# A change to a kernel

A Trainium2 kernel in raw Bass. Each change is traced through the code before it is run; then its result is given, and at the end why.

## The inputs

From the reference program:

~~~python
D_MODEL = 1024
BATCH = 1
SEQ = 256
DEPTH = 1
A_HEADS = 8
A_HEAD_DIM = 128
IDX_HEADS = 8
IDX_DIM = 64
TOPK_MAX = 256
Q_BLOCK = 128
REL_BUCKETS = 32
REL_MAX_DIST = 128
B_HEADS = 8
B_HEAD_DIM = D_MODEL // B_HEADS
B_CHUNK = 64
C_HEADS = 4
C_QK_DIM = 256
C_V_DIM = 512
C_CHUNK = 128
N_GROUPS = 4
EXPERTS_PER_GROUP = 8
N_EXPERTS = N_GROUPS * EXPERTS_PER_GROUP
EXPERT_TOPK = 2
D_EXPERT = 512
EPS = 1e-6
A_WIDTH = A_HEADS * A_HEAD_DIM
B_WIDTH = B_HEADS * B_HEAD_DIM
C_QK_WIDTH = C_HEADS * C_QK_DIM
C_V_WIDTH = C_HEADS * C_V_DIM
IN_SPLITS = (A_WIDTH, A_WIDTH, A_WIDTH, IDX_HEADS * IDX_DIM, IDX_DIM, IDX_HEADS,
             B_WIDTH, B_WIDTH, B_WIDTH, B_WIDTH,
             C_QK_WIDTH, C_QK_WIDTH, C_V_WIDTH, C_V_WIDTH,
             D_MODEL, D_MODEL, D_MODEL)
N_IN = sum(IN_SPLITS)
DEPTH_2 = 2
N_A = DEPTH_2 // 2
N_B = DEPTH_2 - N_A
D_FF = ((8 * D_MODEL // 3 + 127) // 128) * 128
FFN_RES_SCALE = 0.5
D_A = 2 * D_MODEL
CHUNK = 128
SGU_GROUPS = 8
def setup_inputs(seed=0):
    out = dict(first_inputs(seed))
    for name, value in second_inputs(seed + 1).items():
        if name != "x":
            out[name + "_2"] = value
    return out
def setup_inputs(seed=0):
    import zlib
    import numpy as np
    out = dict(_drawn_inputs(seed))
    spreads = {}
    factors = {'norm2_g': 2.765,
     'hgrn_norm_g': 4.145,
     'router_group_b': 64.0,
     'router_expert_b': 8.0,
     'ffn_norm_2': 3.866,
     'mix_norm_2': 3.916,
     'a_ln_g_2': 33.074,
     'a_ln_b_2': 32.238,
     'a_b_s_2': 4.81,
     'kv_norm_2': 20.349,
     'final_norm_2': 8.328}
    for name, (base, spread) in spreads.items():
        noise = np.random.default_rng([zlib.crc32(name.encode()), seed]).standard_normal(out[name].shape)
        drawn = base * np.exp(spread * noise) if base else spread * noise
        out[name] = jnp.asarray(drawn.astype(out[name].dtype))
    for name, factor in factors.items():
        out[name] = (out[name] * factor).astype(out[name].dtype)
    return out
~~~

## The kernel

This version passes the check below. Parts that the changes do not touch are left out, as marked.

~~~python
from contextlib import ExitStack
import numpy as np
import concourse.bass as bass
from concourse import mybir
F32 = mybir.dt.float32
F32R = mybir.dt.float32r
U32 = mybir.dt.uint32
I32 = mybir.dt.int32
ALU = mybir.AluOpType
ACT = mybir.ActivationFunctionType
AX = mybir.AxisListType.X
NR = 5
NH = 4
NQ = 8
EPS = 1e-6
LN_EPS = 1e-5
BIG = 1e30
# ... lines 18 to 22 left out
C_ID, C_ONE, C_J, C_SU, C_SL, C_UI, C_IOTA, C_CM = range(0, 1024, 128)
C_LV = 1024
# ... lines 25 to 28 left out
C_QM, C_RANK = 0, 4
# ... lines 30 to 41 left out
    def wait_ge(self, *key):
        if key not in self.at:
            assert self.dry, key
            return
        s, v = self.at[key]
        if self.past.get(id(s), 0) < v:
            self.past[id(s)] = v
            self.e.wait_ge(s.sem, v)
# ... lines 50 to 67 left out
        self.succ, self.final, self.raw, self.after = None, None, None, None
# ... lines 69 to 75 left out
        self.end, self.name, self.kind = info.get("end", False), info.get("name"), info.get("kind")
        self.width = info.get("width", 512)
        self.after = None
# ... lines 79 to 86 left out
def rv(ap):
    return ap.bitcast(F32R)
def v256(ap):
    return ap.rearrange("p (c n) -> p c n", n=256)
def build(nc, a, out, scr):
    with ExitStack() as ctx:
        base = (nc.sbuf_base + 31) // 32 * 32
        placed = [0]
        def mem(off, n):
            placed[0] += 1
            return nc.alloc_sbuf_tensor_at(f"m{placed[0]}", [128, n], F32, offset=base + 4 * off)[:, :]
        def hl(offh, offl, n):
            return rv(v256(mem(offh, n))), rv(v256(mem(offl, n)))
        bank = [ctx.enter_context(nc.psum_tensor(f"bank{i}", [128, 512], F32)) for i in range(8)]
# ... lines 101 to 110 left out
        slots = {("raw", i): mem(2048 * i, 2048) for i in range(NR)}
# ... lines 112 to 114 left out
        VT = mem(22144, 128)
        V2 = mem(22272, 32)
# ... lines 117 to 130 stand in the diff
        def tiny(n):
            o = top[0]
            top[0] += n
            assert top[0] <= 512
            return small[:, o:o + n]
        plan, G = [], {}
# ... lines 137 to 163 left out
        def plan_gemm2(name, W, kc, cols, evenodd=False):
            G[name] = []
            for g, c in enumerate(cols):
                for k0 in range(0, kc, 8):
                    ld = load(lambda r: r[:, 0:2048].rearrange("p (k n) -> p k n", n=256),
                              W[k0 * 128:(k0 + 8) * 128, c:c + 256].rearrange("(k p) n -> p k n", p=128))
                    for b in range(2):
                        v = ld.raw.rearrange("p (k n) -> p k n", n=256)
                        v = v[:, :, b:256:2] if evenodd else v[:, :, 128 * b:128 * b + 128]
                        G[name].append(Piece(plan, ld, v, 1024, name=name, g=g, b=b, k=k0,
                                             end=k0 + 8 == kc and (kc > 8 or b == 1)))
# ... lines 175 to 183 left out
        def expert_src(e, s):
# ... lines 185 to 191 stand in the diff
                                       for j in range(4)]
# ... lines 193 to 218 left out
        ld = load(lambda r: r[:, 0:576].rearrange("p (k n) -> p k n", n=72),
                  win[:, IK:IK + 72].rearrange("(k p) n -> p k n", p=128))
# ... lines 221 to 248 left out
        ld = load(lambda r: r.rearrange("p (k n) -> p k n", n=256), wkv[:, 0:256].rearrange("(k p) n -> p k n", p=128))
# ... lines 250 to 257 left out
        for p in plan:
            p.before = None
            if p.ada is None:
                p.slot = s % NH
                p.H, p.L = hs[p.slot][:, 0:p.n], ls[p.slot][:, 0:p.n]
# ... lines 263 to 273 stand in the diff
        flag, gw = tiny(1), tiny(8)
        vp, colp, g2p = tiny(24), tiny(16), tiny(8)
        ssq = tiny(4)
        bn, mv = tiny(48), tiny(4)
        ss1, ssr, ssf = tiny(2), tiny(2), [tiny(2) for _ in range(9)]
# ... lines 279 to 299 left out
        mg = mem(33312, 2048)
# ... lines 301 to 304 left out
        obT = hl(24864, 31264, 2048)
# ... lines 306 to 323 stand in the diff
        fin = [rv(mem(28960 + 512 * i, 512)) for i in range(4)]
# ... lines 325 to 360 left out
        rt = {k: tmp2(4) for k in ("g1", "g2", "Gh")}
# ... lines 362 to 403 left out
        where_is = {}
        def tensor(e, w):
            ticks = Ticks()
            holder, turn = {}, {"m": 0, "s": 0}
            def take(which, *key):
                if which in turn:
                    i = 4 * (which == "s") + turn[which] % 4
                    turn[which] += 1
                else:
                    i = which
                if i in holder:
                    w.wait_ge("taken", holder[i])
                holder[i] = key
                where_is[key] = i
                return bank[i]
            def full(ins, *key):
                then_inc(ins, f"full{where_is[key]}", ("full", key))
            def used(ins, p, *keys):
                then_inc(ins, "used", skey(p, "used"),
                         *[("full", k) for k in keys])
            def three(o, s, m, first, last, skip=False):
                e.matmul(o, s[0], m[0], start=first, stop=False, skip_group_check=skip)
                e.matmul(o, s[0], m[1], start=False, stop=False, skip_group_check=skip)
                return e.matmul(o, s[1], m[0], start=False, stop=last, skip_group_check=skip)
            def walk(name):
                for p in G[name]:
                    yield p
                    if p.end:
                        ticks.ended.add(p.name)
                    ticks.tick()
            def parts(p, o, n):
                return rv(p.H)[:, o:o + n], rv(p.L)[:, o:o + n]
# ... lines 436 to 466 left out
            def turn_pair(key, src, c, D=None):
                b = take("s", *key)
                for i in range(4):
                    v = src[:, i % 2, (c + i // 2) * 128:(c + i // 2 + 1) * 128]
                    o = b[:, 128 * i:128 * i + 128]
                    if D is None:
                        ins = e.transpose(o, v, K(C_ID))
                    else:
                        w.wait_ge(("f2" if key[0] == "kv" else key[0]) + "D", i % 2)
                        ins = e.matmul(o, v, D[:, 128 * (i % 2):128 * (i % 2) + 128], start=True, stop=True)
                full(ins, *key)
# ... lines 478 to 593 left out
            def retention():
                for h in range(4):
# ... lines 596 to 609 left out
                    w.wait_ge("taken", ("cd", h))
                    for i in range(2):
# ... lines 612 to 617 left out
                        full(ins, "co", h, i)
# ... lines 619 to 624 stand in the diff
            def slow_turn(name, src, key, chunks):
                w.wait_ge(*key)
                for c in range(0, chunks, 2):
# ... lines 628 to 696 stand in the diff
                                       start=i == 0, stop=i == 1)
# ... lines 698 to 704 left out
# ... lines 705 to 715 stand in the diff
                for i in range(2):
                    c = 2 * (s - 4) + i
                    w.wait_ge("taken", ("et", q))
                    for n in range(2):
                        for j, ld in enumerate(XL["set", q, s]):
                            w.wait_ge("ld", ld.n)
                            ins = e.matmul(b[n][32 * j:32 * j + 32, :], eT[q % 2][:, 128 * c + 32 * j:128 * c + 32 * j + 32],
                                           ld.raw[:, 1024 * i + 512 * n:1024 * i + 512 * n + 512], start=c == 0, stop=c == 3,
                                           skip_group_check=True)
                then_inc(ins, "ex_used", ("exu", q, s), ("full", ("ed", q)))
            def experts():
                for q in range(NQ):
# ... lines 728 to 731 left out
# ... lines 732 to 740 stand in the diff
# ... lines 741 to 747 left out
            def scatter(q):
                for t in range(2):
                    for n in range(2):
                        b = take(4 + n, "ey", q, t, n)
                        w.wait_ge("finL", q, n)
# ... lines 753 to 904 left out
            for p in walk("iw"):
                w.wait_ge(*skey(p, "L"))
# ... lines 907 to 930 left out
            ticks.spawn(slow_turn("ocT", oc.rearrange("p (t n) -> p t n", t=2), ("oc2",), 16))
# ... lines 932 to 938 stand in the diff
            held = dict(holder)
# ... lines 940 to 962 left out
            for p in walk("kk"):
                w.wait_ge(*skey(p, "L"))
# ... lines 965 to 979 left out
        def scalar(e, w):
            ticks = Ticks()
            split = [0]
            def inc(ins, what, *keys):
                then_inc(ins, "act_" + what, *keys)
            def taken(ins, *key, also=()):
                then_inc(ins, f"bank{where_is[key]}_act", ("taken", key), *also)
            def got(*key):
                w.wait_ge("full", key)
                return bank[where_is[key]]
# ... lines 990 to 1000 left out
            def walk(name):
                for p in G[name]:
                    ahead(p)
                    yield p
                    if p.end:
                        ticks.ended.add(p.name)
                    ticks.tick()
# ... lines 1008 to 1046 left out
            def split_high(name, T, src, key):
                w.wait_ge(*key)
                for i in range(2):
                    o = T[0].rearrange("p c n -> p (c n)")[:, 1024 * i:1024 * i + 1024]
                    inc(e.activation(o, src[:, 1024 * i:1024 * i + 1024], ACT.Copy), "split", (name + "H", i))
# ... lines 1052 to 1158 left out
            def branch(name):
                for i in range(4):
                    def ev_gate(p):
# ... lines 1162 to 1166 left out
                        elif name == "C":
# ... lines 1168 to 1185 stand in the diff
                    w.wait_ge("finf", q, n)
                    if q:
                        w.wait_ge("full", ("ey", q - 1, 1, 1))
                    inc(e.activation(fin[2 * n], sg if n else hgx, ACT.Copy), "moe", ("finH", q, n))
# ... lines 1190 to 1199 stand in the diff
                    b = got("et", q)
                    if q > 1:
                        w.wait_ge("exu", q - 2, 5)
                    taken(e.activation(eT[q % 2], b[:, :], ACT.Copy), "et", q)
                    hidden_high(q)
            def overflow():
# ... lines 1206 to 1209 left out
                for ex in range(32):
                    for t in range(2):
                        b = got("og", ex, 0, t)
                        if ex:
                            w.wait_ge("taken", ("og", ex - 1, 1, t))
                        taken(e.activation(osg[t], b[:, :], ACT.Silu), "og", ex, 0, t)
                    for t in range(2):
                        b = got("ot", ex, t)
                        if ex:
                            w.wait_ge("ovu", ex - 1, 5)
# ... lines 1220 to 1363 left out
            ticks.spawn(slow_turn("ocT", ocT, 16))
# ... lines 1365 to 1400 stand in the diff
                w.wait_ge("y", 7, t, 1)
# ... lines 1402 to 1441 left out
        def vector(e, w):
# ... lines 1443 to 1445 left out
            def inc(ins, what, *keys):
                then_inc(ins, "dve_" + what, *keys)
            def taken(ins, *key, also=()):
                then_inc(ins, f"bank{where_is[key]}_dve", ("taken", key), *also)
            def got(*key):
                w.wait_ge("full", key)
                return bank[where_is[key]]
            def then(ins):
                links[0] += 1
                then_inc(ins, "dve_chain", ("chain", links[0]))
                w.wait_ge("chain", links[0])
# ... lines 1457 to 1482 left out
            def walk(name):
                for p in G[name]:
                    ahead(p)
                    yield p
                    if p.end:
                        ticks.ended.add(p.name)
                    ticks.tick()
# ... lines 1490 to 1545 left out
            def split_low(name, T, src):
                for i in range(2):
                    w.wait_ge(name + "H", i)
                    H, L = [z.rearrange("p c n -> p (c n)")[:, 1024 * i:1024 * i + 1024] for z in T]
                    inc(e.tensor_tensor(L, src[:, 1024 * i:1024 * i + 1024], H.bitcast(F32), ALU.subtract), "split",
                        (name + "L", i))
# ... lines 1552 to 1686 left out
                    taken(e.tensor_tensor(A[:, 256:384], b[:, 256:384], dec[:, 0:128], ALU.mult), "cd", h)
# ... lines 1688 to 1697 left out
            def branch(name):
                for i in range(4):
                    def ev_out(p):
# ... lines 1701 to 1706 left out
                        if name == "A":
                            w.wait_ge("ob2")
                            taken(e.tensor_tensor(mg[:, 512 * i:512 * i + 512], s, b[:, :], ALU.mult), *key,
                                  also=[("bs", "A", i), ("mg", "A", i)])
# ... lines 1711 to 1730 stand in the diff
                                            op1=ALU.mult))
                w.wait_ge("colp", 9)
                inc(e.scalar_tensor_tensor(out=g2p, in0=colp[:, 8:16], scalar=1.0, in1=vp[:, 16:24], op0=ALU.add,
                                           op1=ALU.mult), "router", ("g2p",))
                w.wait_ge("router")
                inc(e.tensor_tensor(rWs, rW, cols[:, 16:24].unsqueeze(2).to_broadcast([128, 8, 36]), ALU.mult), "router",
                    ("rWs",))
# ... lines 1738 to 1745 stand in the diff
                s2 = ssq.rearrange("p (t g) -> p t g", g=2)
                inc(e.tensor_reduce(ssr, s2, AX, ALU.add), "route", ("rss",))
# ... lines 1748 to 1750 left out
                w.wait_ge("taken", ("rbias",))
# ... lines 1752 to 1755 left out
                w.wait_ge("taken", ("lg", 1))
# ... lines 1757 to 1771 stand in the diff
                then(ins)
                then(e.tensor_copy(R["m8"][:, :, 0:2], R["E"][:, :, 0:2]))
# ... lines 1774 to 1811 stand in the diff
                                      KX[:, C_QM:C_QM + 4].unsqueeze(1).to_broadcast([128, 8, 4]), ALU.mult), "gw")
                w.wait_ge("taken", ("gw",))
                inc(e.tensor_reduce(gw, R["gm"],
                                    AX, ALU.add), "route", ("gw",))
            def experts():
                w.wait_ge("gt", 11)
# ... lines 1818 to 1823 stand in the diff
                    w.wait_ge("sg", q)
                    w.wait_ge("gw")
                    if q:
                        w.wait_ge("full", ("et", q - 1))
                        w.wait_ge("finL", q - 1, 1)
# ... lines 1829 to 1981 left out
            taken(e.tensor_copy(V2[:, 8:17], b[:, 128:137]), "rows", also=[("vt",)])
# ... lines 1983 to 2049 left out
            ticks.spawn(slow_turn("ocT", ocT, 16))
# ... lines 2051 to 2067 stand in the diff
            when(e, w, overflow)
# ... lines 2069 to 2108 left out
        def gpsimd(e, w):
            ticks = Ticks()
            def inc(ins, what, *keys):
                then_inc(ins, "pool_" + what, *keys)
# ... lines 2113 to 2194 left out
                        inc(e.tensor_tensor(m, m, gs[name][:, o:o + n], ALU.add), "mg", ("mg", name, i, b), ("bs", name, i))
# ... lines 2196 to 2240 left out
            run("cv")
# ... lines 2242 to 2254 stand in the diff
            run("zu")
# ... lines 2256 to 2264 left out
        def sync(e, w):
            split = [0]
            fetched = set()
            def fetch(ld):
                if ld.prev:
                    w.wait_ge(*(ld.prev.release or skey(ld.prev.final, "L")))
                then_inc(e.dma_start(ld.dst(ld.raw), ld.src), f"ld_{ld.slot[0]}{ld.slot[1]}", ("ld", ld.n), by=16)
                fetched.add(ld.n)
            def ahead(p):
                while split[0] < reach(p):
                    q = plan[split[0]]
                    split[0] += 1
                    if q.load.final is q and q.load.succ and q.load.succ.n not in fetched:
                        fetch(q.load.succ)
# ... lines 2279 to 2282 left out
            def first(kind, n):
                return next(ld for ld in loads if ld.slot == (kind, n))
            def branch(name):
                for i in range(4):
# ... lines 2287 to 2289 left out
                    if g in (4, 10) and q:
                        kind = g // 2
                        if kind == 2:
                            w.wait_ge(*skey(G["Aw3"][-1], "used"))
                        else:
                            w.wait_ge("full", ("ocT", 7))
                        then_inc(e.dma_start(gt1 if kind == 2 else gt2, a["ada_b"][0][kind * 1024:(kind + 1) * 1024]
                                             .partition_broadcast(128)), f"gt_in{kind}", ("gt_b", kind), by=16)
                    if name == "C":
# ... lines 2299 to 2304 stand in the diff
                    for s in range(6):
# ... lines 2306 to 2312 left out
            then_inc(e.dma_start(KX, a["consts"][:, C_N:]), "consts_in", ("consts",), by=16)
# ... lines 2314 to 2330 left out
            for g in range(4):
# ... lines 2332 to 2337 stand in the diff
                for s in range(6):
# ... lines 2339 to 2345 left out
            w.wait_ge("exu", 7, 5)
# ... lines 2347 to 2391 left out
    parts = [f(p == j), f(1.0), f(p + j == 127), f(p < j), f(p > j), f(p <= j), f(j), f(np.where(j <= p, 0.0, -BIG))]
# ... lines 2393 to 2395 left out
    lg = np.log(1.0 - 2.0 ** (-5.0 - np.arange(4)))
# ... lines 2397 to 2405 left out
    return np.ascontiguousarray(np.concatenate(parts, axis=1).astype(np.float32))
# ... lines 2407 to 2433 left out
~~~

## The check

Each version is built for the chip and then run in the instruction-level simulator with its race detector on. The run must end, and the outputs must be finite and agree with the reference within bounds. A version can fail by a data race, a semaphore race, a deadlock, NaN or inf, wrong values, a read of memory that it has not written, or a refusal by the build. The simulator fills memory that was never written with NaN and refuses most reads of bytes that still belong to an earlier tile.

## Change 1, to the kernel above

~~~diff
--- before.py
+++ after.py
@@ -117,14 +117,15 @@
         x = mem(22304, 2048).rearrange("p (t n) -> p t n", t=2)
         small = mem(24352, 512)
         KX = mem(53120, 36)
-        ex_slots = [("ex", i) for i in range(13)]
         for i, o in enumerate((31264, 24864, 44576, 48688)):
             slots["ex", i] = mem(o, 2048)
             slots["over", i] = mem(o, 2048)
-        for i in range(5):
-            ex_slots[4 + i] = ("raw", i)
+        slots["ex", 4] = mem(18432 + C_LV, 2048)
         for i in range(4):
-            slots["ex", 9 + i] = mem(10240 + 2048 * i, 2048)
+            slots["ex", 5 + i] = mem(10240 + 2048 * i, 2048)
+        for i in range(3):
+            slots["pre", i] = mem(37408 + 2048 * i, 2048)
+        ex_ring = [("ex", i) for i in range(5)] + [("raw", i) for i in range(5)] + [("ex", i) for i in range(5, 9)]
         def K(c, n=128):
             return KC[:, c:c + n]
         top = [0]
@@ -185,7 +186,8 @@
             W = a[("expert_w_gate", "expert_w_up", "expert_w_down")[s // 2]][0, e]
             return W.rearrange("(p h k) n -> p h (k n)", p=128, h=2)[:, s % 2, :]
         def plan_experts():
-            order = ex_slots * 14 + [("raw", i) for i in range(5)] + [("ex", i) for i in (9, 0, 1, 2, 3)]
+            order = ex_ring[:5] + [("pre", i) for i in range(3)] + ex_ring[5:] + ex_ring * 12
+            order += ex_ring[:5] + [("raw", 3), ("raw", 4)]
             for q in range(NQ):
                 for s in range(6):
                     XL["set", q, s] = [load(lambda r: r, expert_src(4 * q + j, s), order.pop(0), ("exu", q, s))
@@ -263,11 +265,11 @@
                 p.before, had[p.slot] = had[p.slot], p
                 s += 1
         last_wo, first_ffn = G["wo"][-1].j, G["f0g0"][0].j
-        for p in plan[first_ffn:first_ffn + NH]:
-            p.after = ("exu", 7, 4)
+        for i, p in enumerate(plan[first_ffn:first_ffn + NH]):
+            p.after = ("exu", 7, 3 if i < 2 else 4)
         def skey(p, what):
             return (what, p.j)
-        eps, cs, cols, g1, g2 = tiny(2), tiny(8), tiny(32), tiny(8), tiny(8)
+        eps, cs, cols, g1, g2 = tiny(4), tiny(8), tiny(32), tiny(8), tiny(8)
         lbz, lb, omlb = tiny(8), tiny(8), tiny(8)
         m8, mx, sm_ = [tiny(8), tiny(8)], tiny(16), tiny(16)
         ssb, rc = tiny(16), tiny(8)
@@ -306,18 +308,20 @@
         cgs = mem(35872, 512)
         ocT = hl(35360, 39456, 4096)
         mgT = hl(26912, 28960, 2048)
-        rW, rWg, rWs = [mem(33312 + 288 * i, 288).rearrange("p (k n) -> p k n", n=36) for i in range(3)]
-        rB = mem(34176, 36)
-        wos = mem(34592, 512)
-        rj = mem(35104, 512)
-        rF = v256(mem(41504, 2048))
+        rW, rWg, rWs = [mem(o, 288).rearrange("p (k n) -> p k n", n=36) for o in (50736, 21504, 21792)]
+        rB = mem(51024, 36)
+        wos = mem(34336, 512)
+        rj = mem(34848, 512)
+        rF = [v256(mem(o, 1024)) for o in (33312, 46624)]
+        rC = mem(51424, 128)
         xs = [rv(mem(o, 2048).rearrange("p (t n) -> p t n", t=2)) for o in (26912, 28960)]
-        Z = mem(50736, 1024)
+        Z = mem(51064, 360)
         GW = mem(51760, 128).rearrange("p (t n) -> p t n", t=2)
         rk = mem(51888, 64)
         Sx = mem(33312, 2048).rearrange("p (t n) -> p t n", t=2)
         ST = rv(mem(26912, 2048)).rearrange("p (q n) -> p q n", q=NQ)
-        XG = mem(35360, 8192).rearrange("p (k n) -> p k n", k=8)
+        XG = mem(35360, 8192).rearrange("p (q k n) -> p q k n", q=NQ, k=8)
+        parts_of = [(0, 2), (2, 5), (5, 8)]
         sg, hgx = mem(43552, 512), mem(44064, 512)
         eT = [mem(46624, 512), mem(47136, 512)]
         y = [mem(47664, 1024), mem(50736, 1024)]
@@ -619,6 +623,8 @@
                         yield
             def branch(name, XT, ready, kc):
                 for i in range(4):
+                    if name == "C" and i == 2:
+                        router_bias()
                     gemm2(f"{name}g{i}", hT, h_ready)
                     gemm2(f"{name}w{i}", XT, ready, kc)
                     ada(*adas[name][i])
@@ -628,69 +634,109 @@
                     turn_pair((name, c // 2), src, c)
                     yield
                 yield
-            def gather(hh, banks):
-                for k in range(8):
-                    b = take(banks[k % len(banks)], "ga", hh, k)
-                    n = 0
-                    for i in range(2):
-                        w.wait_ge("Sx", hh, i)
-                        for part in range(2):
-                            w.wait_ge("xs", part, i)
-                            ins = e.matmul(b[:, :], xs[part][:, i, k:1024:8], rv(Sx[:, i, 512 * hh:512 * hh + 512]),
-                                           start=n == 0, stop=n == 3)
-                            n += 1
-                    full(ins, "ga", hh, k)
+            def warm(n):
+                for _ in range(n):
+                    e.matmul(bank[where_is["wo", 0, 1]][:, 0:128], K(C_ID), K(C_ONE), start=True, stop=True)
+            def gather(g, banks):
+                q0, q1 = parts_of[g]
+                n = 128 * (q1 - q0)
+                per = 512 // n
+                o = {}
+                for k0 in range(0, 8, 8 if g == 0 else 1):
+                    ks = range(k0, k0 + (8 if g == 0 else 1))
+                    for part, i in ((0, 0), (0, 1), (1, 0), (1, 1)):
+                        w.wait_ge("xs", part, i)
+                        w.wait_ge("Sx", g, i)
+                        for k in ks:
+                            if (part, i) == (0, 0) and k % per == 0:
+                                o[k // per] = take(banks[k // per % len(banks)], "ga", g, k // per)
+                            ins = e.matmul(o[k // per][:, k % per * n:k % per * n + n], xs[part][:, i, k:1024:8],
+                                           rv(Sx[:, i, 128 * q0:128 * q1]), start=(part, i) == (0, 0),
+                                           stop=(part, i) == (1, 1), skip_group_check=True)
+                            if (part, i) == (1, 1) and k % per == per - 1:
+                                full(ins, "ga", g, k // per)
             def router_bias():
                 w.wait_ge("rWs")
                 b = take("s", "rbias")
                 for c in range(8):
                     ins = e.matmul(b[:, 0:36], K(C_ONE), rWs[:, c, :], start=c == 0, stop=c == 7)
                 full(ins, "rbias")
-            def x_turn(g):
-                for t in range(2):
+            def x_turn(g, ts=(0, 1)):
+                for t in ts:
                     w.wait_ge("x1", t, g)
-                for cp in (2 * g, 2 * g + 1):
-                    turn_pair(("r", cp), x, 2 * cp)
-            def router(g, b):
-                for t in range(2):
-                    for c in range(4 * g, 4 * g + 4):
-                        w.wait_ge("rF", c // 2)
-                        w.wait_ge("rWg")
-                        ins = e.matmul(b[t][:, 0:36], rF[:, c, 128 * t:128 * t + 128], rWg[:, c, :], start=c == 0, stop=c == 7)
+                    b = take("s", "r", g, t)
+                    for c in range(4):
+                        o = 512 * g + 128 * c
+                        ins = e.transpose(b[:, 128 * c:128 * c + 128], x[:, t, o:o + 128], K(C_ID))
+                    full(ins, "r", g, t)
+            def router(g, b, ts=(0, 1)):
+                for t in ts:
+                    w.wait_ge("taken", ("r", g, t))
+                    w.wait_ge("rWg")
+                    for c in range(4):
+                        ins = e.matmul(b[t][:, 0:36], rF[g][:, c, 128 * t:128 * t + 128], rWg[:, 4 * g + c, :],
+                                       start=g == 0 and c == 0, stop=g == 1 and c == 3)
                     if g:
                         full(ins, "lg", t)
             def w_out():
                 o, lg = {}, {}
-                for p in walk("wo"):
-                    if p.g and p.k == 4:
-                        x_turn(0)
-                    if p.g and p.k == 6:
-                        lg = [take("s", "lg", t) for t in range(2)]
-                        router(0, lg)
-                    w.wait_ge(*skey(p, "L"))
+                def step(p, t):
                     for i in range(p.m):
                         k = p.k + i
-                        w.wait_ge("mgL", k // 4)
+                        w.wait_ge("mgL", k // 2)
+                        if k == 0:
+                            o[t] = take("m", "wo", p.g, t)
+                        rows = slice(128 * t, 128 * t + 128)
+                        ins = three(o[t][:, :], (mgT[0][:, k, rows], mgT[1][:, k, rows]), parts(p, 512 * i, 512),
+                                    k == 0, k == 7)
+                    return ins
+                held = []
+                for p in walk("wo"):
+                    w.wait_ge(*skey(p, "L"))
+                    if p.k < 4:
                         for t in range(2):
-                            if k == 0:
-                                o[t] = take("m", "wo", p.g, t)
-                            rows = slice(128 * t, 128 * t + 128)
-                            ins = three(o[t][:, :], (mgT[0][:, k, rows], mgT[1][:, k, rows]), parts(p, 512 * i, 512),
-                                        k == 0, k == 7)
-                    used(ins, p, *([("wo", p.g, t) for t in range(2)] if p.end else []))
-                x_turn(1)
-                router(1, lg)
+                            ins = step(p, t)
+                        used(ins, p)
+                        continue
+                    held.append(p)
+                    if p.k < 6:
+                        if p.g:
+                            x_turn(0)
+                            lg = [take("s", "lg", t) for t in range(2)]
+                        continue
+                    for t in range(2):
+                        for h in held:
+                            ins = step(h, t)
+                            if t:
+                                used(ins, h, *([("wo", p.g, 1)] if h is p else []))
+                        if t == 0:
+                            full(ins, "wo", p.g, 0)
+                    held.clear()
+                    if p.g == 0:
+                        continue
+                    router(0, lg)
+                    x_turn(1, (0,))
+                    warm(4)
+                    router(1, lg, (0,))
+                    warm(2)
+                    x_turn(1, (1,))
+                    warm(4)
+                    router(1, lg, (1,))
+                    warm(10)
             def route():
                 w.wait_ge("SEL")
-                b = take("s", "rank")
-                e.matmul(b[:, 0:32], K(C_SU), GW[:, 0, 0:32], start=True, stop=True)
-                e.matmul(b[:, 32:64], K(C_SU), GW[:, 1, 0:32], start=True, stop=False)
-                e.matmul(b[:, 32:64], K(C_ONE), GW[:, 0, 0:32], start=False, stop=True)
-                e.matmul(b[:, 64:96], K(C_ONE), GW[:, 0, 0:32], start=True, stop=False)
-                full(e.matmul(b[:, 64:96], K(C_ONE), GW[:, 1, 0:32], start=False, stop=True), "rank")
-                gather(0, (0, 1, 2, 3))
+                b = take(3, "rank")
+                e.matmul(b[:, 0:32], rC, GW[:, 0, 0:32], start=True, stop=True)
+                e.matmul(b[:, 32:64], rC, GW[:, 1, 0:32], start=True, stop=False)
+                full(e.matmul(b[:, 32:64], K(C_ONE), GW[:, 0, 0:32], start=False, stop=True), "rank")
+                b = take(2, "sum")
+                e.matmul(b[:, 0:32], K(C_ONE), GW[:, 0, 0:32], start=True, stop=False)
+                full(e.matmul(b[:, 0:32], K(C_ONE), GW[:, 1, 0:32], start=False, stop=True), "sum")
+                warm(3)
+                gather(0, (4, 5, 6, 7))
+            def slot_gates():
                 w.wait_ge("GT")
-                b = take(4, "gw")
+                b = take(1, "gw")
                 for q in range(NQ):
                     for i in range(2):
                         ins = e.matmul(b[:, 4 * q:4 * q + 4], Sx[:, i, 128 * q:128 * q + 128], GW[:, i, 32 + 4 * q:36 + 4 * q],
@@ -705,11 +751,10 @@
             def up(q, s, b):
                 for i in range(4):
                     k = 4 * (s % 2) + i
-                    w.wait_ge("XG", q // 4, k)
+                    w.wait_ge("XG", (q + 1) // 3, k)
                     for j, ld in enumerate(XL["set", q, s]):
                         w.wait_ge("ld", ld.n)
-                        c = 128 * q + 32 * j
-                        ins = e.matmul(b[32 * j:32 * j + 32, :], XG[:, k, c:c + 32], ld.raw[:, 512 * i:512 * i + 512],
+                        ins = e.matmul(b[32 * j:32 * j + 32, :], XG[:, q, k, 32 * j:32 * j + 32], ld.raw[:, 512 * i:512 * i + 512],
                                        start=k == 0, stop=k == 7, skip_group_check=True)
                 then_inc(ins, "ex_used", ("exu", q, s), ("full", ("eu", q, s // 2)))
             def down(q, s, b):
@@ -732,9 +777,12 @@
                     up(q, 1, b)
                     b = take(2 + q % 2, "eu", q, 1)
                     up(q, 2, b)
+                    if q == 0:
+                        slot_gates()
                     up(q, 3, b)
                     if q == 0:
                         gather(1, (4, 5, 6, 7))
+                        gather(2, (4, 5, 6, 7))
                         slots_turned()
                     w.wait_ge("hg", q)
                     b = take(5, "et", q)
@@ -932,7 +980,6 @@
             branch("B", obT, lambda k: ("obT", k // 2), 8)
             ticks.join()
             branch("C", ocT, lambda k: ("ocT", k // 2), 16)
-            router_bias()
             w_out()
             route()
             experts()
@@ -1168,18 +1215,31 @@
                             w.wait_ge("full", ("ada", 5))
                         taken(e.activation(gs[name], b[:, :], ACT.Sigmoid), p.name, p.g, also=[("bg_s", name, i)])
                     run(f"{name}g{i}", ev_gate)
+                    if name == "C" and i == 3:
+                        e.activation(eps[:, 2:3], eps[:, 0:1], ACT.Sqrt)
+                        for j in range(3):
+                            mg_high(j)
                     run(f"{name}w{i}")
                     run(("ada", *adas[name][i]))
+            def mg_high(j):
+                w.wait_ge(*skey(G["Cg3"][-1], "used"))
+                w.wait_ge("mg", "C", j, 1)
+                o = slice(512 * j, 512 * j + 512)
+                inc(e.activation(mgT[0].rearrange("p c n -> p (c n)")[:, o], mg[:, o], ACT.Copy), "split", ("mgH", j))
             def x_high():
                 w.wait_ge(*skey(G["wo"][-1], "used"))
                 for i in range(2):
                     w.wait_ge("rrec")
                     inc(e.activation(xs[0][:, i, :], x[:, i, :], ACT.Copy, scale=ssr[:, i:i + 1]), "xs", ("xs", 0, i))
-            def gather(hh):
+            def gather(g):
+                q0, q1 = parts_of[g]
+                n = 128 * (q1 - q0)
+                per = 512 // n
                 for k in range(1, 8, 2):
-                    b = got("ga", hh, k)
-                    taken(e.activation(XG[:, k, 512 * hh:512 * hh + 512], b[:, :], ACT.Identity, scale=g2p[:, k:k + 1],
-                                       bias=colp[:, k:k + 1]), "ga", hh, k, also=[("XG", hh, k)])
+                    b = got("ga", g, k // per)
+                    z = b[:, k % per * n:k % per * n + n].rearrange("p (q n) -> p q n", n=128)
+                    taken(e.activation(XG[:, q0:q1, k, :], z, ACT.Identity, scale=g2p[:, k:k + 1], bias=colp[:, k:k + 1]),
+                          "ga", g, k // per, also=[("XG", g, k)])
             def hidden_high(q):
                 for n in range(2):
                     w.wait_ge("full", ("ed", q))
@@ -1190,10 +1250,12 @@
             def experts():
                 for q in range(NQ):
                     b = got("eu", q, 0)
-                    w.wait_ge(*(("finL", q - 1, 1) if q else ("gw",)))
+                    if q:
+                        w.wait_ge("finL", q - 1, 1)
                     taken(e.activation(sg, b[:, :], ACT.Silu), "eu", q, 0, also=[("sg", q)])
                     if q == 0:
                         gather(1)
+                        gather(2)
                         for s in range(NQ):
                             b = got("ST", s)
                             taken(e.activation(ST[:, s, :], b[:, 0:256], ACT.Copy), "ST", s)
@@ -1365,36 +1427,35 @@
             branch("B")
             ticks.join()
             branch("C")
-            split_high("mg", mgT, mg, ("mg", "C", 3, 1))
-            def x_copy(cp):
-                b = got("r", cp)
-                taken(e.activation(rF[:, 2 * cp:2 * cp + 2, :].rearrange("p c n -> p (c n)"), b[:, :], ACT.Copy), "r", cp,
-                      also=[("rF", cp)])
-            def x_squares(g):
-                for t in range(2):
-                    w.wait_ge("x1", t, g)
-                    if g or t:
-                        w.wait_ge("rsq", 2 * g + t - 1)
-                    c = 2 * t + g
-                    inc(e.activation(rj, x[:, t, 512 * g:512 * g + 512], ACT.Square, accum_out=ssq[:, c:c + 1]), "sq",
-                        ("rsq", 2 * g + t))
+            mg_high(3)
+            def x_copy(g, t):
+                b = got("r", g, t)
+                taken(e.activation(rF[g][:, :, 128 * t:128 * t + 128], b[:, :].rearrange("p (c n) -> p c n", n=128), ACT.Copy),
+                      "r", g, t)
+            def x_square(g, t):
+                w.wait_ge("x1", t, g)
+                if g or t:
+                    w.wait_ge("rsq", 2 * g + t - 1)
+                c = 2 * t + g
+                inc(e.activation(rj, x[:, t, 512 * g:512 * g + 512], ACT.Square, accum_out=ssq[:, c:c + 1]), "sq",
+                    ("rsq", 2 * g + t))
             for p in walk("wo"):
                 if p.g and p.k == 4:
-                    x_squares(0)
-                if p.g and p.k == 6:
-                    x_copy(0)
-                    x_copy(1)
-            x_squares(1)
-            x_copy(2)
-            x_copy(3)
+                    x_square(0, 0)
+                    x_square(0, 1)
+                    x_copy(0, 0)
+                    x_copy(0, 1)
+            for t in range(2):
+                x_square(1, t)
+                x_copy(1, t)
             w.wait_ge("rss")
             root(ssr, 1024, eps[:, 0:1], ("rroot",))
+            x_high()
+            gather(0)
             w.wait_ge("gexp0")
             inc(e.activation(rt["g2"], rt["g1"], ACT.Exp), "route", ("gexp",))
             w.wait_ge("d0")
             inc(e.activation(rt["E"], rt["d"], ACT.Exp), "route", ("E",))
-            x_high()
-            gather(0)
             experts()
             when(e, w, overflow)
             for t in range(2):
@@ -1711,20 +1772,47 @@
                         else:
                             c = o if name == "C" else 0
                             taken(e.tensor_tensor(s, s, b[:, 0:n], ALU.mult), *key, also=[("bsv", name, i, int(c > 0))])
+                    if name == "C" and i == 1:
+                        router_weights()
                     run(f"{name}g{i}")
+                    if name == "C" and i == 3:
+                        for j in range(3):
+                            mg_low(j)
                     run(f"{name}w{i}", ev_out)
                     run_ada(*adas[name][i])
-            def x_low():
-                for i in range(2):
-                    w.wait_ge("xs", 0, i)
-                    inc(e.scalar_tensor_tensor(out=xs[1][:, i, :], in0=x[:, i, :], scalar=ssr[:, i:i + 1],
-                                               in1=xs[0][:, i, :].bitcast(F32), op0=ALU.mult, op1=ALU.subtract), "xs",
-                        ("xs", 1, i))
-            def gather(hh):
+                    if name == "C" and i == 2:
+                        b = got("rbias")
+                        taken(e.tensor_tensor(rt["bias"], b[:, 0:36], rB, ALU.add), "rbias")
+            def mg_low(j):
+                w.wait_ge("mgH", j)
+                o = slice(512 * j, 512 * j + 512)
+                H, L = [z.rearrange("p c n -> p (c n)")[:, o] for z in mgT]
+                inc(e.tensor_tensor(L, mg[:, o], H.bitcast(F32), ALU.subtract), "split", ("mgL", j))
+            def x_low(i):
+                w.wait_ge("xs", 0, i)
+                inc(e.scalar_tensor_tensor(out=xs[1][:, i, :], in0=x[:, i, :], scalar=ssr[:, i:i + 1],
+                                           in1=xs[0][:, i, :].bitcast(F32), op0=ALU.mult, op1=ALU.subtract), "xs", ("xs", 1, i))
+            def slots_of(g):
+                q0, q1 = parts_of[g]
+                n = 4 * (q1 - q0)
+                b = bank[where_is["rank",]]
+                for t in range(2):
+                    o = rv(Sx[:, t, 128 * q0:128 * q1]).rearrange("p (e r) -> p e r", r=32)
+                    v = b[:, 32 * t + 4 * q0:32 * t + 4 * q1].unsqueeze(2).to_broadcast([128, n, 32])
+                    inc(e.tensor_tensor(o, KX[:, C_RANK:C_RANK + 32].unsqueeze(1).to_broadcast([128, n, 32]), v, ALU.is_equal),
+                        "route", ("Sx", g, t))
+            def gather(g):
+                q0, q1 = parts_of[g]
+                n = 128 * (q1 - q0)
+                per = 512 // n
                 for k in range(0, 8, 2):
-                    b = got("ga", hh, k)
-                    taken(e.tensor_scalar(XG[:, k, 512 * hh:512 * hh + 512], b[:, :], g2p[:, k:k + 1], colp[:, k:k + 1],
-                                          ALU.mult, ALU.add), "ga", hh, k, also=[("XG", hh, k)])
+                    b = got("ga", g, k // per)
+                    z = b[:, k % per * n:k % per * n + n].rearrange("p (q n) -> p q n", n=128)
+                    ins = e.tensor_scalar(XG[:, q0:q1, k, :], z, g2p[:, k:k + 1], colp[:, k:k + 1], ALU.mult, ALU.add)
+                    if per > 1:
+                        inc(ins, "xg", ("XG", g, k))
+                    else:
+                        taken(ins, "ga", g, k, also=[("XG", g, k)])
             def router_weights():
                 w.wait_ge("cols", 9)
                 then(e.scalar_tensor_tensor(out=g2, in0=cols[:, 24:32], scalar=1.0, in1=VT[:, 56:64], op0=ALU.add,
@@ -1738,8 +1826,8 @@
                 inc(e.tensor_tensor(rWg, rW, g2.unsqueeze(2).to_broadcast([128, 8, 36]), ALU.mult), "router", ("rWg",))
                 then(e.tensor_scalar(rt["i8"], K(C_IOTA, 8), -128.0, None, ALU.add))
                 then(e.tensor_scalar(rt["m8"], K(C_IOTA, 16).rearrange("p (t n) -> p t n", t=2), 0.0, BIG, ALU.mult, ALU.add))
-                b = got("rbias")
-                taken(e.tensor_tensor(rt["bias"], b[:, 0:36], rB, ALU.add), "rbias")
+                inc(e.scalar_tensor_tensor(out=rC, in0=K(C_ID), scalar=-1000.0, in1=K(C_SU), op0=ALU.mult, op1=ALU.add),
+                    "router", ("rC",))
             def route():
                 R = rt
                 w.wait_ge("rsq", 3)
@@ -1757,15 +1845,21 @@
                 gl, el, Gh = R["Lg"][:, :, 0:4], R["Lg"][:, :, 4:36], R["Gh"]
                 def bc(z, n):
                     return z.unsqueeze(2).to_broadcast([128, 2, n])
-                io = R["i8"][:, 0:4].unsqueeze(1).to_broadcast([128, 2, 4])
+                io = R["i8"][:, 0:4]
                 then(e.tensor_reduce(R["m"], gl, AX, ALU.max))
-                then(e.tensor_tensor(R["g1"], gl, bc(R["m"], 4), ALU.is_equal))
-                then(e.tensor_tensor(R["g1"], R["g1"], io, ALU.mult))
+                for t in range(2):
+                    ins = e.scalar_tensor_tensor(out=R["g1"][:, t, :], in0=gl[:, t, :], scalar=R["m"][:, t:t + 1], in1=io,
+                                                 op0=ALU.is_equal, op1=ALU.mult)
+                then(ins)
                 then(e.tensor_reduce(R["m2"], R["g1"], AX, ALU.min))
-                then(e.tensor_tensor(Gh, io, bc(R["m2"], 4), ALU.is_equal))
-                inc(e.tensor_tensor(R["g1"], gl, bc(R["m"], 4), ALU.subtract), "route", ("gexp0",))
-                then(e.tensor_tensor(R["pr"], el.rearrange("p t (g e) -> p t g e", g=4),
-                                     Gh.unsqueeze(3).to_broadcast([128, 2, 4, 8]), ALU.mult))
+                for t in range(2):
+                    ins = e.scalar_tensor_tensor(out=R["pr"][:, t], in0=io.unsqueeze(2).to_broadcast([128, 4, 8]),
+                                                 scalar=R["m2"][:, t:t + 1], in1=el[:, t, :].rearrange("p (g e) -> p g e", g=4),
+                                                 op0=ALU.is_equal, op1=ALU.mult)
+                inc(ins, "route", ("pr",))
+                inc(e.tensor_tensor(Gh, io.unsqueeze(1).to_broadcast([128, 2, 4]), bc(R["m2"], 4), ALU.is_equal), "route",
+                    ("Gh",))
+                w.wait_ge("pr")
                 then(e.tensor_reduce(R["ing"], R["pr"].rearrange("p t g e -> p t e g"), AX, ALU.add))
                 for t in range(2):
                     ins = e.max(R["E"][:, t, :], R["ing"][:, t, :])
@@ -1774,38 +1868,42 @@
                 for t in range(2):
                     ins = e.match_replace(R["rep"][:, t, :], R["m8"][:, t, :], R["ing"][:, t, :], GONE)
                 then(ins)
-                then(e.tensor_scalar(R["sel"], R["rep"], -2e38, None, ALU.is_le))
                 SEL, GT = [GW[:, :, o:o + 32].rearrange("p t (g e) -> p t g e", g=4) for o in (0, 32)]
                 hot = Gh.unsqueeze(3).to_broadcast([128, 2, 4, 8])
-                inc(e.tensor_tensor(SEL, hot, R["sel"].unsqueeze(2).to_broadcast([128, 2, 4, 8]), ALU.mult), "route", ("SEL",))
+                w.wait_ge("Gh")
+                for t in range(2):
+                    ins = e.scalar_tensor_tensor(out=SEL[:, t], in0=R["rep"][:, t, :].unsqueeze(1).to_broadcast([128, 4, 8]),
+                                                 scalar=-2e38, in1=Gh[:, t, :].unsqueeze(2).to_broadcast([128, 4, 8]),
+                                                 op0=ALU.is_le, op1=ALU.mult)
+                inc(ins, "route", ("SEL",))
+                inc(e.tensor_tensor(R["g1"], gl, bc(R["m"], 4), ALU.subtract), "route", ("gexp0",))
                 inc(e.tensor_tensor(R["d"], R["ing"], bc(R["m8"][:, :, 0:1].rearrange("p t n -> p (t n)"), 8), ALU.subtract),
                     "route", ("d0",))
-                x_low()
-                b = got("rank")
-                w.wait_ge("SEL")
-                then(e.scalar_tensor_tensor(out=rk, in0=GW[:, :, 0:32], scalar=-1000.0,
-                                            in1=b[:, 0:64].rearrange("p (t n) -> p t n", t=2), op0=ALU.mult, op1=ALU.add))
-                for hh in range(2):
-                    for t in range(2):
-                        o = rv(Sx[:, t, 512 * hh:512 * hh + 512]).rearrange("p (e r) -> p e r", r=32)
-                        v = rk[:, 32 * t + 16 * hh:32 * t + 16 * hh + 16].unsqueeze(2).to_broadcast([128, 16, 32])
-                        inc(e.tensor_tensor(o, KX[:, C_RANK:C_RANK + 32].unsqueeze(1).to_broadcast([128, 16, 32]), v,
-                                            ALU.is_equal), "route", ("Sx", hh, t))
+                x_low(0)
+                got("rank")
+                slots_of(0)
+                x_low(1)
+                slots_of(1)
+                inc(e.tensor_scalar(R["sel"], R["rep"], -2e38, None, ALU.is_le), "route", ("sel",))
+                gather(0)
+                slots_of(2)
+                taken(e.tensor_copy(rk, bank[where_is["rank",]][:, 0:64]), "rank", also=[("rk",)])
+                b = got("sum")
+                inc(e.tensor_reduce(R["cm"], b[:, 0:32], AX, ALU.max), "route", ("cm",))
+                w.wait_ge("cm")
+                taken(e.tensor_scalar(R["fl"], R["cm"], 32.5, None, ALU.is_gt), "sum")
+                w.wait_ge("taken", ("sum",))
+                inc(e.tensor_copy(flag.bitcast(I32), R["fl"]), "route", ("gi",))
                 w.wait_ge("gexp")
                 then(e.tensor_reduce(R["gs"], R["g2"], AX, ALU.add))
                 w.wait_ge("E")
+                w.wait_ge("sel")
                 then(e.tensor_tensor(R["E"], R["E"], R["sel"], ALU.mult))
                 then(e.tensor_reduce(R["den"], R["E"], AX, ALU.add))
                 then(e.tensor_tensor(R["den"], R["den"], R["gs"], ALU.mult))
                 then(e.reciprocal(R["den"], R["den"]))
                 then(e.tensor_tensor(R["wg"], R["E"], bc(R["den"], 8), ALU.mult))
                 inc(e.tensor_tensor(GT, hot, R["wg"].unsqueeze(2).to_broadcast([128, 2, 4, 8]), ALU.mult), "route", ("GT",))
-                gather(0)
-                b = bank[where_is["rank",]]
-                then(e.tensor_reduce(R["cm"], b[:, 64:96], AX, ALU.max))
-                taken(e.tensor_scalar(R["fl"], R["cm"], 32.5, None, ALU.is_gt), "rank")
-                w.wait_ge("taken", ("rank",))
-                inc(e.tensor_copy(flag.bitcast(I32), R["fl"]), "route", ("gi",))
                 b = got("gw")
                 taken(e.tensor_tensor(R["gm"],
                                       b[:, 0:32].rearrange("p (q j) -> p q j", j=4),
@@ -1818,6 +1916,7 @@
                 for q in range(NQ):
                     if q == 0:
                         gather(1)
+                        gather(2)
                     else:
                         add_y(q - 1)
                     b = got("eu", q, 1)
@@ -2051,17 +2150,16 @@
             branch("B")
             ticks.join()
             branch("C")
-            split_low("mg", mgT, mg)
+            mg_low(3)
             def ev_wo(p):
                 for t in range(2):
                     b = got("wo", p.g, t)
                     w.wait_ge("gt", 5)
-                    w.wait_ge(*(("x1", 1 - t, p.g - (t == 0)) if p.g or t else ("mgL", 1)))
+                    w.wait_ge(*(("x1", 1 - t, p.g - (t == 0)) if p.g or t else ("mgL", 3)))
                     taken(e.tensor_tensor(wos, b[:, :], gt1[:, 512 * p.g:512 * p.g + 512], ALU.mult), "wo", p.g, t)
                     w.wait_ge("taken", ("wo", p.g, t))
                     o = x[:, t, 512 * p.g:512 * p.g + 512]
                     inc(e.tensor_tensor(o, o, wos, ALU.add), "x", ("x1", t, p.g))
-            router_weights()
             run("wo", ev_wo)
             route()
             experts()
@@ -2242,13 +2340,13 @@
             run("bg", ev_bg)
             ticks.join()
             branch("B")
-            branch("C")
-            w.wait_ge("mgL", 1)
+            w.wait_ge("full", ("ocT", 7))
             for dst, src in ((rW[:, :, 0:4], a["router_group_w"][0].rearrange("(k p) n -> p k n", p=128)),
                              (rW[:, :, 4:36], a["router_expert_w"][0].rearrange("(k p) n -> p k n", p=128)),
                              (rB[:, 0:4], a["router_group_b"][0].partition_broadcast(128)),
                              (rB[:, 4:36], a["router_expert_b"][0].partition_broadcast(128))):
                 then_inc(e.dma_start(dst, src), "router_in", ("router",), by=16)
+            branch("C")
             when(e, w, lambda: w.wait_ge("ov_y"))
             run("zv")
             ticks.spawn(sgu_norm())
@@ -2299,6 +2397,9 @@
                         w.wait_ge("full", ("ocT", 7))
                         w.wait_ge(*skey(G["Bw3"][-1], "used"))
                         fetch(first("ex", i))
+                        if i == 0:
+                            w.wait_ge("taken", ("cd", 3))
+                            fetch(first("ex", 4))
             def overflow():
                 w.wait_ge("y", 7, 1, 1)
                 for ex in range(32):
@@ -2332,6 +2433,10 @@
                 run(f"cg{g}", ("ada", *later[4 + g]))
             branch("B")
             branch("C")
+            ahead(G["wo"][0])
+            w.wait_ge(*skey(G["Cw3"][-1], "used"))
+            for i in range(3):
+                fetch(first("pre", i))
             run("wo")
             w.wait_ge(*skey(G["wo"][-1], "used"))
             for q in range(NQ):
~~~

### Trace

1. The hunks in order.
 - Slots: `ex 4` moves to 19456..21504 (floats), `ex 5..8` take 10240..18432, `pre 0..2` take 37408..43552; `ex_ring` is new.
 - `plan_experts` gets a new order of 192 loads; the first FFN pieces get `p.after` of 3 or 4.
 - `eps` grows to 4. `rW`, `rWg`, `rWs`, `rB`, `wos`, `rj`, `rF`, `Z` move; `rC` is new; `XG` becomes `[p, q, k, n]`.
 - Tensor: `router_bias` moves into branch C; new `warm`, three-part `gather`, per-(g, t) `x_turn` and `router`, reworked `w_out`, `rank` in bank 3, `sum` in bank 2, `gw` in bank 1.
 - Scalar: `mg_high` pieces, `gather(g)`, `x_copy(g, t)`, order of the exps.
 - Vector: `mg_low`, `slots_of`, `gather(g)`, fused route operations, `sel`, `sum`.
 - Pool: the router DMAs go before branch C. Sync: fetches of `ex 4` and `pre`.

2. Does the order have 192 loads? 5 + 3 + 9 + 14·12 = 185, plus 7 is 192 = 8·6·4. In q 7, loads 180..183 are raw 4, ex 5, 6, 7; load 184 (s = 4) is ex 8. So ex 5..7 retire at s = 3 and ex 8 at s = 4, which is the shape of `3 if i < 2 else 4`. The definitions of `hs` and `ls` are left out.

3. Do the `pre` loads collide with `XG`? They are loads 5, 6, 7: q 0, s 1, j 1..3, read by `up(0, 1)`. `XG` for q 0 and 1 is 35360..37408, below `pre`. Part 1 first writes at 37408, after `got("ga", 1, ...)`; that matmul is issued after `up(0, 3)`. The Trainium skill states that matmuls complete in program order, so `up(0, 1)` has read its weights. The loads wait for the last `Cw3` piece, so `ocT` has been read. Closed.

4. Do the moved tiles fit? `Z` is 51064..51424 and `rC` starts at 51424. The `rt` shapes seen sum to about 358, but the allocator is left out. `Sx` (33312..35360) overlays `rF[0]`, `wos` and `rj`. Its writer waits for `lg` full (after the reads of `rF`) and for `rsq` 3, whose square waits for `x1` 1 1, the add that last reads `wos`. `wos` over `mg` waits for `mgL` 3. Closed by those lines.

5. Router weights: Pool waits for `("full", ("ocT", 7))`, then loads `rW`; Vector waits for `router` and writes `rWg`, `rWs`, `rC`; Tensor waits for `rWs` before `rbias`. Vector takes `rbias` at the end of i = 2. No wait is seen to point backwards; when `cols 9` is produced is left out.

6. `w_out`: pieces k = 0, 2 run at once; k = 4 is held; k = 6 runs both held pieces for t = 0, then t = 1. `full(ins, "wo", p.g, 0)` and `used(... ("wo", p.g, 1))` give both keys. `mgL` keys are k//2 = 0..3, and `mg_low(0..3)` produces all four. `r 1 0` reuses the bank of `r 0 0` after its `taken`. Does `warm` hit a live bank? It writes the bank of `wo 0 1`, already read once `x1 0 1` has arrived. Whether that bank is 2 or 3, held by `sum` and `rank` at `warm(3)`, depends on the count of `take("m")` in left-out lines; no finding rests on it.

7. Now `gather(0)`: q0, q1 = 0, 2, so n = 256, per = 2 and ks = 0..7. The loop is `for part, i in ((0, 0), (0, 1), (1, 0), (1, 1))` outside and `for k in ks` inside. Banks: k 0, 1 in bank 4; k 2, 3 in 5; k 4, 5 in 6; k 6, 7 in 7.
 First trips: (0, 0), k = 0 writes bank 4 columns 0..255 with `start=(part, i) == (0, 0)`, true. Then (0, 0), k = 1 writes columns 256..511 of bank 4, also with start true. Both outputs cover 128 partitions, hence all four quadrants.
 Are these two groups open together? Yes: the accumulating matmuls of k = 0 come only in the next pass.
 The Trainium skill's PSUM page says that a first matmul clears the written bits of the whole 2 KiB bank over the quadrants written, not only of its own columns. So the start of k = 1 clears the bits set by k = 0.

8. Follow it. Pass (0, 1), k = 0: start false, bits clear, so the product overwrites columns 0..255 and sets their bits. The product of `xs[0][:, 0]` is lost. Passes (1, 0) and (1, 1) then add. For k = 1 nothing clears after its own start, so all four products add. A middle trip, k = 4 with k = 5 in bank 6, behaves as k = 0; k = 6 with k = 7 likewise. Thus k = 0, 2, 4, 6 lose the high part of tokens 0..127 and keep only its low residue. `skip_group_check=True` leaves the group check out.
 Does another use show the safe form? `up` interleaves j, but each j writes its own 32-partition quadrant. `gw` and `rank` finish one column group before the next starts. Parts 1 and 2 have n = 384, per = 1, one group per bank. Only part 0 is hit.

9. Does the loss reach an output? `XG[:, 0:2, k, :]` for even k is evacuated by Vector with scale and bias, so it stays finite but holds nearly only the bias for slots filled from the first token tile. `up(0, ...)` and `up(1, ...)` contract over those k for experts 0..7, and the result is scattered and added into `y`. It matters if any of tokens 0..127 chooses group 0, one of four groups; the large group bias makes the shares uneven, so this is likely rather than proved.

10. A second question in the same banks: Vector evacuates k even and Scalar k odd, both released by the one `full(ins, "ga", g, k // per)`. Both read bank 4 with nothing between them. The PSUM page lists read against read on one bank and quadrant as a collision on the chip. Whether the race detector reports two reads is not shown. Reuse is safe: Vector's `xg` keys are awaited by `up(0, 0)` and `up(0, 1)` through `("XG", 0, k)` before `gather(1)` rewrites banks 4..7.

11. The rest: `slots_of` has one PSUM input (`rank`), and `rC` folds in the former −1000 term. `sum` has its own bank, so its matmuls do not meet the reads of `rank`. `gw` is awaited by Vector after `GT`, and Tensor issues it after `up(0, 2)`, which needs only part 0 of `XG`. No cycle is seen.

12. Ranking: the lost products of step 8 occur on every schedule, since they follow from Tensor's program order. The double read of step 10 is possible and depends on the detector. The forecast is finite but wrong expert outputs for experts 0..7, with a reported bank conflict as the alternative.

Verdict before the run: it gives wrong values (chance of passing: 15 in 100).

### Result

The version failed with a data race.

~~~text
PsumBankConflict: PSUM bank conflict (core 0): Activation READ(bank4) and the earlier DVE READ(bank4) both use PSUM bank 4, partitions 0-31, and nothing orders them: the earlier instruction is DVE instruction #600 and engine Activation is only synchronized with DVE instructions through #596.
Prior Instruction I-20585 : DVE TensorScalarPtr wait:S[full4]>=36 out=[dt.float32@m125_173_set:[[8192, 128], [1024, 2], [1, 128]]] in=[dt.float32@bank4_set:[[512, 128], [1, 256]], dt.float32@m18_66_set+205:[[512, 128], [1, 1]], dt.float32@m18_66_set+189:[[512, 128], [1, 1]]] op0=AluOpType.mult reverse0=False op1=AluOpType.add reverse1=False apply_transpose=False is_tensor_scalar_addr=False is_scalar_tensor_tensor=False is_tensor_tensor_scan=False negate_second_output=False  update:S[dve_xg]++1
Current Instruction I-17485 : ACT Activation wait:S[full4]>=36 out=[dt.float32@m125_173_set+128:[[8192, 128], [1024, 2], [1, 128]]] in=[dt.float32@bank4_set+256:[[512, 128], [1, 256]], dt.float32@m18_66_set+190:[[512, 128], [1, 1]], dt.float32@m18_66_set+206:[[512, 128], [1, 1]], 0] func=ActivationFunctionType.Identity  update:S[bank4_act]++1
~~~

## Trying a fix

Step 10 found the reported fault: Activation reads `bank4` from column 256 (k = 1) while DVE instruction #600 reads columns 0..255 (k = 0), both behind `full4` >= 36. Each bank needs one evacuating engine. Steps 7 and 8 found a second fault there: only the bank's first matmul may carry `start`.

~~~diff
--- before.py
+++ after.py
@@ -652,5 +652,5 @@
                                 o[k // per] = take(banks[k // per % len(banks)], "ga", g, k // per)
                             ins = e.matmul(o[k // per][:, k % per * n:k % per * n + n], xs[part][:, i, k:1024:8],
-                                           rv(Sx[:, i, 128 * q0:128 * q1]), start=(part, i) == (0, 0),
+                                           rv(Sx[:, i, 128 * q0:128 * q1]), start=(part, i) == (0, 0) and k % per == 0,
                                            stop=(part, i) == (1, 1), skip_group_check=True)
                             if (part, i) == (1, 1) and k % per == per - 1:
@@ -1236,9 +1236,10 @@
                 n = 128 * (q1 - q0)
                 per = 512 // n
-                for k in range(1, 8, 2):
+                for k in [j for j in range(8) if j // per % 2 == 1]:
                     b = got("ga", g, k // per)
                     z = b[:, k % per * n:k % per * n + n].rearrange("p (q n) -> p q n", n=128)
-                    taken(e.activation(XG[:, q0:q1, k, :], z, ACT.Identity, scale=g2p[:, k:k + 1], bias=colp[:, k:k + 1]),
-                          "ga", g, k // per, also=[("XG", g, k)])
+                    ins = e.activation(XG[:, q0:q1, k, :], z, ACT.Identity, scale=g2p[:, k:k + 1], bias=colp[:, k:k + 1])
+                    if k % per == per - 1:
+                        taken(ins, "ga", g, k // per, also=[("XG", g, j) for j in range(k - per + 1, k + 1)])
             def hidden_high(q):
                 for n in range(2):
@@ -1806,12 +1807,10 @@
                 n = 128 * (q1 - q0)
                 per = 512 // n
-                for k in range(0, 8, 2):
+                for k in [j for j in range(8) if j // per % 2 == 0]:
                     b = got("ga", g, k // per)
                     z = b[:, k % per * n:k % per * n + n].rearrange("p (q n) -> p q n", n=128)
                     ins = e.tensor_scalar(XG[:, q0:q1, k, :], z, g2p[:, k:k + 1], colp[:, k:k + 1], ALU.mult, ALU.add)
-                    if per > 1:
-                        inc(ins, "xg", ("XG", g, k))
-                    else:
-                        taken(ins, "ga", g, k, also=[("XG", g, k)])
+                    if k % per == per - 1:
+                        taken(ins, "ga", g, k // per, also=[("XG", g, j) for j in range(k - per + 1, k + 1)])
             def router_weights():
                 w.wait_ge("cols", 9)
~~~

In part 0 Vector alone reads banks 4 and 6 and Scalar alone reads 5 and 7, and the last read of a bank releases it and both `XG` keys. With one `start` per bank, the odd k's first product finds clear bits and overwrites. Parts 1 and 2 keep their split. The keys rest on in-order completion within an engine. The main risk is a later fault that the early stop hid, such as the bank used by `warm` or a left-out wait. Chance of passing: 72 in 100.

The patched version passed the check.

The run confirms that the check finds no fault once each bank of part 0 has one reader and one `start`; it was not run on a chip, and neither the `start` hunk nor the two evacuation hunks were run alone. The patch cures the fault. It gives up separate `XG` keys for the two chunks of a bank. "only the bank's first matmul may carry `start`" is too strict: a second group may also start after the first has finished, as in `rank`. "Each bank needs one evacuating engine" is too strict as well: two engines may read one bank if a wait puts one read after the other.

## Why change 1 failed

The deciding rule is the one in the Trainium skill's PSUM page: two engines may not use one bank and quadrant unordered, reads included. Before the change each k filled a whole bank, so parity of k also separated the banks.

The chip has the same hazard when the two reads overlap in time: that page measured ScalarE reads against VectorE reads at disjoint columns raising `PSUM_COLLISION`, with wrong data.

The trace in hindsight. Step 10 reached the exact pair, "Both read bank 4 with nothing between them", then left it open with "Whether the race detector reports two reads is not shown". Step 12 therefore ranked it as merely possible. The check names a race detector, and the PSUM page names reads against reads as a collision. With one shared `full` key and no wait between the readers, they are unordered on every schedule. The conflict also arises at the evacuation, before any output can be compared, so it should have ranked first.

Steps 7 and 8 hold by the PSUM page's zero-region rule, but their effect on the output was not seen, as the race stopped the check. The patched version lacks that second fault as well.

To carry over. When a change packs two chunks into one PSUM bank, recheck that work split between Vector and Scalar by chunk parity still gives each bank and quadrant one reader at a time, since even two unordered reads conflict. Check also that no chunk's start falls inside another chunk's open accumulation in that bank and quadrant.
